# A change to a kernel

A Trainium2 kernel in raw Bass. Each change is traced through the code before it is run; then its result is given, and at the end why.

## The inputs

From the reference program:

~~~python
D_MODEL = 1024
BATCH = 1
SEQ = 256
DEPTH = 2
MLA_HEADS = 8
MLA_Q_LORA = 256
MLA_KV_LORA = 128
MLA_NOPE = 64
MLA_ROPE = 32
MLA_V = 64
MLA_WIDTH = MLA_HEADS * MLA_V
DIFF_HEADS = 4
DIFF_HEAD_DIM = 64
DIFF_WIDTH = DIFF_HEADS * 2 * DIFF_HEAD_DIM
DIFF_ROT = DIFF_HEAD_DIM // 4
ROPE_THETA = 500000.0
Q_BLOCK = 128
DEEPNORM_ALPHA = (2 * DEPTH) ** 0.25
DEEPNORM_BETA = (8 * DEPTH) ** -0.25
LN_EPS = 1e-5
RMS_EPS = 1e-6
IN_SPLITS = (MLA_Q_LORA, MLA_KV_LORA, MLA_ROPE, MLA_WIDTH,
             DIFF_WIDTH, DIFF_WIDTH, DIFF_WIDTH, DIFF_WIDTH, 2 * D_MODEL)
IN_COLS = sum(IN_SPLITS)
GRID_W = 64
CTX_LEN = 256
N_MIXERS = 2
N_HEADS = 16
N_KV_HEADS = 4
HEAD_DIM = 64
GROUP = N_HEADS // N_KV_HEADS
Q_WIDTH = N_HEADS * HEAD_DIM
KV_WIDTH = N_KV_HEADS * HEAD_DIM
WINDOW = 128
BLOCK = 128
SPAN = BLOCK + 2 * WINDOW
ROPE_BASE = 10000.0
AXIS_DIM = HEAD_DIM // 2
FOURIER_GROUPS = 4
FOURIER_GROUP_CH = D_MODEL // FOURIER_GROUPS
D_FF = 2816
N_MOD = 9
NEG_INF = -1e30
def setup_inputs(seed=0):
    out = dict(first_inputs(seed))
    for name, value in second_inputs(seed + 1).items():
        if name != "x":
            out[name + "_2"] = value
    return out
def setup_inputs(seed=0):
    import zlib
    import numpy as np
    out = dict(_drawn_inputs(seed))
    spreads = {}
    factors = {'g_q': 8.0,
     'w_q_up': 3.138,
     'g_kv': 8.0,
     'w_kv_up': 2.707,
     'diff_lambda': 3.002,
     'g_diff': 8.0,
     'w_branch_a': 2.687,
     'b_merge': 8.0,
     'mod_b_2': 4.091,
     'attn_bqkv_2': 8.0,
     'attn_sink_2': 8.0}
    for name, (base, spread) in spreads.items():
        noise = np.random.default_rng([zlib.crc32(name.encode()), seed]).standard_normal(out[name].shape)
        drawn = base * np.exp(spread * noise) if base else spread * noise
        out[name] = __import__('jax').numpy.asarray(drawn.astype(out[name].dtype))
    for name, factor in factors.items():
        out[name] = (out[name] * factor).astype(out[name].dtype)
    return out
~~~

## The kernel

This version passes the check below. Parts that the changes do not touch are left out, as marked.

~~~python
import math
from contextlib import ExitStack, contextmanager
import numpy as np
import concourse.bass as bass
from concourse import mybir
F32 = mybir.dt.float32
F32R = mybir.dt.float32r
ACT = mybir.ActivationFunctionType
ALU = mybir.AluOpType
AX = mybir.AxisListType
P = 128
TOK = 256
NT = TOK // P
D = 1024
KD = D // P
LAYERS = 2
Q_LORA, KV_LORA, ROPE = 256, 128, 32
HEADS, NOPE, DV = 8, 64, 64
QK = NOPE + ROPE
DHEADS, DD = 4, 64
DROT = DD // 4
LOW = Q_LORA + KV_LORA + ROPE
WIDE = 4608
GATE_A, Q_D, K_D, V_D, GATE_B, GATES = 0, 512, 1024, 1536, 2048, 2560
IN_COLS = LOW + WIDE
MLA_SCALE = 1.0 / math.sqrt(QK)
DIFF_SCALE = 1.0 / math.sqrt(DD)
DEEPNORM = (2 * LAYERS) ** 0.25
LN_EPS, RMS_EPS, DIFF_EPS = 1e-5, 1e-6, 1e-5
AH, AKV, AD = 16, 4, 64
QKV = AH * AD + 2 * AKV * AD
ROPED = AH + AKV
WINDOW = 128
ATT_SCALE = AD ** -0.5
FF = 2816
FC = 256
N_FC = FF // FC
KF = FF // P
N_MOD = 9
MOD_COLS = N_MOD * KD
MOD_CHUNKS = N_MOD * D // 512
CTX_CHUNKS = 5 * D // 512 // LAYERS
FGROUPS, FCH = 4, 256
FHALF = FCH // 2 + 1
RAW_SLOTS = 5
PIECE = 1024
LOAD = 2 * PIECE
RAW_PIECES = 2 * RAW_SLOTS
SPLIT_SLOTS = 6
EARLY = 2
LEAD = SPLIT_SLOTS - 1
LAYER_PIECES = 64
MOD_RING = 2
N_GATES = 7
# ... lines 55 to 60 stand in the diff
BANKS = ACC + TURN + SCORE
ATT_SCORE = [SCORE, ACC[0:2]]
ATT_TURN = [*TURN, ACC[3]]
ATT_OUT = ACC[2]
ATT_MOVES_DVE = (4, 5, 7)
HEAD_PIECES, DIFF_PIECES = [1, 1, 1, 1, 1, 1, 1, 1], [2, 2, 2, 2]
C_LAT, C_CTX, G_Q, G_KV, G_DIFF, N_SMALL = 0, KD, 2 * KD, 2 * KD + 4, 2 * KD + 6, 2 * KD + 8
class Counts:
    def __init__(self):
        self.value, self.steps = {}, {}
    def next(self, name, n=1):
        self.value[name] = self.value.get(name, 0) + n
        self.steps[name] = self.steps.get(name, 0) + n
        return self.value[name]
    def now(self, name):
        return self.value.get(name, 0)
    @contextmanager
    def loop(self, eng, times, per):
        before, steps = dict(self.value), dict(self.steps)
        with eng.Fori(0, times) as turn:
            for name, n in per.items():
                self.value[name] = before.get(name, 0) + turn * n
            yield turn
            made = {k: v - steps.get(k, 0) for k, v in self.steps.items() if v != steps.get(k, 0)}
            assert made == {k: v for k, v in per.items() if v}, f"the loop's body makes {made}, not {per}"
        for name, n in per.items():
            self.value[name] = before.get(name, 0) + times * n
            self.steps[name] = steps.get(name, 0) + times * n
def piece_part(r, i):
    at = i % LAYER_PIECES if i < LAYERS * LAYER_PIECES else 4
    if at < 4:
        return r.rearrange("p (k n) -> p k n", k=2)[:, :, 0:LOW]
    return r[:, 0:384 if 24 <= at < 28 else 256 if 28 <= at < 32 else PIECE]
def program(nc, a, out):
    with ExitStack() as ctx:
        scope = [ctx]
        def sb(name, shape, dt=F32):
            return scope[0].enter_context(nc.sbuf_tensor(name, shape, dt))
        def sem(name):
            return ctx.enter_context(nc.semaphore(name))
        gate_vectors = nc.dram_tensor("gate_vectors", (N_GATES, D), F32).ap()
        bank = {b: ctx.enter_context(nc.psum_tensor(b, [P, 512], F32)) for b in BANKS}
        raw_scope = ExitStack()
        scope[0] = raw_scope
        raw = sb("raw", [P, RAW_SLOTS, LOAD])
        raw_scope.close()
# ... lines 107 to 115 stand in the diff
        ones = sb("ones", [P, P])
        tables = sb("tables", [P, NT, 2 * ROPE + 2 * DROT + 2 * AD])
        ln_rows = sb("ln_rows", [P, 2, D])
        cols = sb("cols", [P, N_SMALL])
        modb = sb("modb", [P, LAYERS, MOD_COLS])
        mod_lat = sb("mod_lat", [P, LAYERS, MOD_COLS])
        mod_ctx = sb("mod_ctx", [P, MOD_COLS])
        silu_c = sb("silu_c", [P, 2 * KD])
        sink = sb("sink", [P, AH])
        neg_sink = sb("neg_sink", [P, AH])
        lam_const = sb("lam_const", [P, 2 * LAYERS])
        neg_lam = sb("neg_lam", [P, LAYERS])
        diff_gain = sb("diff_gain", [P, LAYERS])
        gains = sb("gains", [P, 4])
        free = sb("free", [P, len(BANKS) + 3])
        neg_mean = sb("neg_mean", [P, NT])
        x_sum = sb("x_sum", [P, NT, 2])
        square_sum = sb("square_sum", [P, NT])
        inv_std = sb("inv_std", [P, NT, 2])
        mean_factor = sb("mean_factor", [P, 1])
        eps = sb("eps", [P, 1])
        turned = sb("turned", [P, 2, 512])
        squares = turned[:].rearrange("p s n -> p (s n)").bitcast(mybir.dt.bfloat16).rearrange("p (t n) -> p t n", t=NT)
        mla_cos, mla_sin = tables[:, :, 0:ROPE], tables[:, :, ROPE:2 * ROPE]
        o = 2 * ROPE
# ... lines 141 to 168 stand in the diff
        probsT = work[:, 2048:3072].rearrange("p (s k q) -> p s k q", s=2, k=NT)
        lam_rows = work[:, 0:LAYERS * 4 * DD]
        lam_prod = work[:, 512:512 + LAYERS * 2 * DD].rearrange("p (a d) -> p a d", d=DD)
# ... lines 172 to 217 stand in the diff
        k_twice = gated[:].rearrange("p c (t h n) -> p c t h n", t=NT, h=AKV)
        att_out = gated[:, 0, 0:2 * TOK].rearrange("p (s q) -> p s q", s=2)
        att_scale = gated[:, 0, 2 * TOK:4 * TOK].rearrange("p (s q) -> p s q", s=2)
        att_probs = att_work[:].rearrange("p (s i t n) -> p s i t n", s=2, i=2, t=NT)
        att_probsT = ctx_x[:].rearrange("p i (k t q) -> p i k t q", k=4, t=NT)
        full = {b: sem(b + "_full") for b in BANKS}
        moved = {b: sem(b + "_moved") for b in BANKS}
        raw_in = [sem(f"raw_in{s}") for s in range(RAW_SLOTS)]
        hi_ready = sem("hi_ready")
        lo_ready = sem("lo_ready")
        piece_done = sem("piece_done")
        turn_hi = sem("turn_hi")
        turn_scaled = sem("turn_scaled")
        x_in = sem("x_in")
        consts_in = sem("consts_in")
        small_in = sem("small_in")
        ln_in = sem("ln_in")
        bias_in = sem("bias_in")
        x_ready = sem("x_ready")
        mod_in = [sem(f"mod_in{s}") for s in range(MOD_RING)]
        mod_step = sem("mod_step")
        ctx_step = sem("ctx_step")
        act_step = sem("act_step")
        dve_step = sem("dve_step")
        low_sq_ready = sem("low_sq_ready")
# ... lines 243 to 263 left out
        ctx_ready = sem("ctx_ready")
        att_in = sem("att_in")
# ... lines 266 to 279 left out
        block = ctx.enter_context(nc.Block())
        @block.sync
        def _(sp):
# ... lines 283 to 289 left out
            for at, n, src in (
                (C_LAT, KD, a["c_2"].rearrange("a (k p) -> (a k) p", p=P)),
                (C_CTX, KD, a["c_ctx_2"].rearrange("(k p) -> k p", p=P)),
# ... lines 293 to 320 left out
            for l in range(LAYERS):
                halves(w_in[l, :, :, 0:LOW], LOW)
                halves(w_in[l, :, :, LOW:LOW + 512])
                def wide_chunks(at):
                    for it in range(2):
                        for u in range(2):
                            halves(w_in[l, :, :, bass.ds(it * 1024 + (LOW + at + 512 * u), 512)])
# ... lines 328 to 341 left out
            def ffn(l, j):
# ... lines 343 to 348 left out
                def down(at):
                    load(two(D), w_down[l, j, :, at, :])
                up(slice(0, FC))
                for it in range(N_FC // 2):
                    for u in range(2):
                        up(bass.ds(it * (2 * FC) + FC * (u + 1), FC))
# ... lines 355 to 357 left out
                for k in range(16, KF, 2):
# ... lines 359 to 372 left out
            for t in range(NT):
                sp.wait_ge(x_ready, NT * 4 * LAYERS + t + 1)
# ... lines 375 to 377 left out
        def _(pool):
# ... lines 379 to 393 left out
            def gate_load(mod, j, stored):
                n = c.now("gate")
                v = (3 * j + 2) * KD
                pool.wait_ge(mods_ready, stored)
                pool.dma_start(gate_vectors[n].rearrange("(k p) -> p k", p=P), mod[:, v:v + KD], allow_slow_non_contiguous=True).then_inc(gate_out, 16)
                pool.wait_ge(gate_out, 16 * c.next("gate"))
                pool.dma_start(gate_row[:], gate_vectors[n].partition_broadcast(P)).then_inc(gate_in, 16)
            pool.wait_ge(small_in, 16 * 8)
            with c.loop(pool, LAYERS, {"x": 2, "mod load": 24}) as l:
                pool.wait_ge(x_ready, c.next("x", 2))
                mod_load(0, bass.ds(l * (5 * 512), 512))
                for t in range(NT):
                    pool.dma_start(wide[:, t, GATES:GATES + 2 * D], a["b_merge"][l].partition_broadcast(P)).then_inc(bias_in, 16)
                norm_rows(a["ln_gamma"][l], a["ln_beta"][l])
                mod_load(0, bass.ds(l * (5 * 512) + 512, 512))
                mod_load(0, bass.ds(l * 512 + CTX_CHUNKS * LAYERS * 512, 512))
# ... lines 410 to 412 left out
            pool.dma_start(ctx_x[:], a["ctx_2"][0].rearrange("(t p) d -> p t d", p=P)).then_inc(ctx_in, 16)
            norm_rows(a["ln_g_2"][0, 0], a["ln_b_2"][0, 0])
            mods_of(0, 2)
            gate_load(mod_lat[:, 0, :], 0, LAYERS)
            mods_of(1, 0)
            pool.wait_ge(x_ready, c.next("x", 2))
            gate_load(mod_ctx, 0, LAYERS)
            pool.wait_ge(ctx_ready, 2)
            pool.dma_start(qkv_bias[:], a["attn_bqkv_2"][0].partition_broadcast(P)).then_inc(att_in, 16)
            pool.dma_start(band[:], a["band"].rearrange("(t p) n -> p t n", p=P)).then_inc(band_in, 16)
            norm_rows(a["ln_g_2"][0, 1], a["ln_b_2"][0, 1])
            gate_load(mod_lat[:, 0, :], 1, LAYERS)
            for u in range(AH // 2):
# ... lines 426 to 434 left out
            gate_load(mod_lat[:, 0, :], 2, LAYERS + 1)
# ... lines 436 to 438 left out
            gate_load(mod_lat[:, 1, :], 0, LAYERS + 2)
            pool.wait_ge(x_ready, c.next("x", 2))
            norm_rows(a["ln_g_2"][1, 1], a["ln_b_2"][1, 1])
            gate_load(mod_lat[:, 1, :], 1, LAYERS + 3)
            pool.wait_ge(x_ready, c.next("x", 2))
            norm_rows(a["ln_g_2"][1, 2], a["ln_b_2"][1, 2])
            gate_load(mod_lat[:, 1, :], 2, LAYERS + 4)
        @block.tensor
        def _(pe):
# ... lines 448 to 500 left out
            def project_first(banks, kept):
# ... lines 502 to 504 left out
                if kept:
                    kept_sums(KEPT_EARLY, MOD_KEPT)
                else:
                    keep_busy("score0", 11)
                for t in range(NT):
                    dst = take(banks[t])
                    for i in range(4):
# ... lines 512 to 521 left out
                        for kk in range(2):
                            k = 2 * i + kk
                            m = product(dst[:], xT_hi[:, k, t * P:t * P + P], xT_lo[:, k, t * P:t * P + P],
                                        w_hi[:, s % SPLIT_SLOTS, kk * 512:kk * 512 + 512], w_lo[:, s % RAW_PIECES, kk * 512:kk * 512 + 512],
                                        k == 0, k == KD - 1)
                        if t == NT - 1:
                            m.then_inc(piece_done, 1)
            def project_by_tile(banks):
                dst = [take(b) for b in banks]
                slots = []
                for t in range(NT):
                    for i in range(4):
# ... lines 534 to 536 left out
                        for kk in range(2):
                            k = 2 * i + kk
                            m = product(dst[t][:], xT_hi[:, k, t * P:t * P + P], xT_lo[:, k, t * P:t * P + P],
                                        w_hi[:, s % SPLIT_SLOTS, kk * 512:kk * 512 + 512], w_lo[:, s % RAW_PIECES, kk * 512:kk * 512 + 512],
                                        k == 0, k == KD - 1)
# ... lines 542 to 565 left out
            def mod_sum(ctx_too):
                pe.wait_ge(mod_step, c.next("mod", 8) + 2 * MOD_RING)
                dst = take("score1")
                for i, acc in enumerate((mod_sum_lat[:], acc_ctx[:, 1, :]) if ctx_too else (mod_sum_lat[:],)):
# ... lines 570 to 573 left out
            def kept_sums(first, last):
                if first == 0:
                    pe.wait_ge(mod_step, c.next("mod", 8 * MOD_KEPT) + 2 * MOD_RING)
                    take("score1")
                for i in range(first, last):
                    for j in range(4):
                        m = nc.tensor.matmul(bank["score1"][:, 4 * i + j:4 * i + j + SUM_COLS], mod_kept[:, i, j * P:j * P + P], ones[:, 0:SUM_COLS],
                                             start=True, stop=True)
                if last == MOD_KEPT:
# ... lines 583 to 587 left out
            for l in range(LAYERS):
# ... lines 589 to 594 left out
            for l in range(LAYERS):
                after = turn(lambda t, k: x[:, t, k * P:k * P + P], x_tile, wait=(5, 10))
                keep_busy("acc0", 5)
                def turn_latents():
                    pe.wait_ge(low_ready, c.next("low"))
                    for tiles in (range(2), range(2, 3)):
                        b = next_turn()
                        dst = take(b)
                        for i, f in enumerate(tiles):
                            for t in range(NT):
                                m = nc.tensor.transpose(dst[:, i * TOK + t * P:i * TOK + t * P + P],
                                                        low[:, t, f * P:f * P + P], ident[:])
                        m.then_inc(full[b], 1)
                project(ACC[0:2], 4, n=LOW, after=after)
# ... lines 609 to 617 left out
                for k in range(2):
                    for half in range(2):
                        s = piece()
                        for t in range(NT):
                            m = product(dst[2 * half + t][:, 0:384], cT_hi[:, k, t * P:t * P + P], cT_lo[:, k, t * P:t * P + P],
# ... lines 623 to 625 left out
                for n in range(4):
# ... lines 627 to 629 left out
                    for t in range(NT):
                        o = n % 2 * 256
                        m = product(dst[n // 2 * 2 + t][:, o:o + 256], cT_hi[:, 2, t * P:t * P + P], cT_lo[:, 2, t * P:t * P + P],
# ... lines 633 to 650 left out
                turn_heads(lambda t, h: wide[:, t, Q_D + h * P:Q_D + h * P + P], P, 2)
                turn_heads(lambda t, h: wide[:, t, K_D + h * P:K_D + h * P + P], P, 2)
                landed(*TURN)
                def scores(h):
                    b = SCORE[h % 2]
                    dst = take(b)
                    for t in range(NT):
                        m = nc.tensor.matmul(dst[:, t * TOK:t * TOK + TOK], qkT[0:QK, h, t * P:t * P + P],
                                             qkT[0:QK, HEADS + h, :], start=True, stop=True)
# ... lines 660 to 681 left out
                def gate_pieces(n):
                    for i in range(gate_at[0], gate_at[0] + n):
# ... lines 684 to 687 left out
                        for t in range(NT):
                            for kk in range(2):
                                k = i % 4 * 2 + kk
                                m = product(bank[ACC[2 + t]][:], xT_hi[:, k, t * P:t * P + P], xT_lo[:, k, t * P:t * P + P],
                                            w_hi[:, s % SPLIT_SLOTS, kk * 512:kk * 512 + 512], w_lo[:, s % RAW_PIECES, kk * 512:kk * 512 + 512],
                                            k == 0, k == KD - 1)
                        m.then_inc(piece_done, 1)
                    gate_at[0] += n
                head_values = lambda h: values(h, turned_in[h], lambda kt: v_a[:, kt, h * DV:h * DV + DV], DV)
                for h in range(HEADS):
                    ready = c.now(SCORE[h % 2]) + 1
                    if h + 1 < HEADS:
# ... lines 700 to 705 left out
                def diff_scores(h):
                    for m_ in range(2):
# ... lines 708 to 710 left out
                        for t in range(NT):
                            m = nc.tensor.matmul(dst[:, t * TOK:t * TOK + TOK], qkdT[r, h, t * P:t * P + P],
                                                 qkdT[r, DHEADS + h, :], start=True, stop=True)
                        m.then_inc(full[b], 1)
                diff_scores(0)
                head_values(HEADS - 1)
                diff_values = lambda h: values(h, turned_in[h], lambda kt: wide[:, kt, V_D + h * P:V_D + h * P + P], P)
                for h in range(DHEADS):
                    gate_pieces(DIFF_PIECES[h])
                    if h + 1 < DHEADS:
# ... lines 721 to 725 left out
                diff_values(DHEADS - 1)
                mod_sum(True)
                after = turn(lambda t, k: wide[:, t, GATE_A + k * P:GATE_A + k * P + P], groups=range(2))
                project(ACC[0:2], 2, k0=0, after=after)
                pe.wait_ge(y_ready, c.next("y"))
                after += turn(lambda t, k: wide[:, t, GATE_B + (k - 4) * P:GATE_B + (k - 4) * P + P], groups=range(2, 4))
# ... lines 732 to 737 left out
                after = turn(lambda t, k: wide[:, t, GATES + k * P:GATES + k * P + P], group_ready=merged_half)
# ... lines 739 to 742 left out
            def ffn(after, mods, then=None, kept=False, by_tile=True):
                def turn_hidden(half):
# ... lines 745 to 747 left out
                    for f in range(2):
                        for t in range(NT):
                            m = nc.tensor.transpose(dst[:, f * TOK + t * P:f * TOK + t * P + P],
                                                    hidden[:, half, t, f * P:f * P + P], ident[:])
# ... lines 752 to 766 left out
                def down(k, s, t):
                    for n in range(2):
                        m = product(dst[2 * n + t][:], hT_hi[:, k, t * P:t * P + P], hT_lo[:, k, t * P:t * P + P],
                                    w_hi[:, s % SPLIT_SLOTS, n * 512:n * 512 + 512], w_lo[:, s % RAW_PIECES, n * 512:n * 512 + 512], k == 0, k == KF - 1)
                    return m
                for k in range(KF - 4):
# ... lines 773 to 780 left out
                for t in range(NT):
                    for i in range(4):
                        if t == 0:
                            slots.append(piece())
                        m = down(KF - 4 + i, slots[i], t)
# ... lines 786 to 789 left out
                if mods:
                    kept_sums(0, KEPT_EARLY if by_tile else MOD_KEPT)
# ... lines 792 to 794 left out
            def turn_ctx_in():
                pe.wait_ge(ctx_in, 16)
                return turn(lambda t, k: ctx_x[:, t, k * P:k * P + P])
            def attention(after):
                for n in range(3):
                    if n == 2:
                        ctx_turned = turn(lambda t, k: ctx_x[:, t, k * P:k * P + P], lambda: pe.wait_ge(ctx_ready, c.next("ctx")))
                    project(ACC[0:2] if n % 2 == 0 else ACC[2:4], 4, after=after if n == 0 else None)
                project(ACC[2:4], 4, after=ctx_turned, xh=ctxT_hi, xl=ctxT_lo)
# ... lines 804 to 811 left out
                for u in range(4):
                    pairs(lambda t, i: qkv[:, t, (2 * u + i) * P:(2 * u + i) * P + P])
# ... lines 814 to 818 left out
                def scores(u):
                    for t in range(NT):
                        for i in range(2):
                            r, b = slice(i * AD, i * AD + AD), ATT_SCORE[i][t]
                            nc.tensor.matmul(take(b)[:], qT[r, u, t * P:t * P + P], kT[r, u // 2, :],
                                             start=True, stop=True).then_inc(full[b], 1)
                turned_at = {}
                def turn_probs(u):
# ... lines 827 to 839 left out
                    for t in range(NT):
                        for i in range(2):
                            m = nc.tensor.matmul(dst[i * AD:i * AD + AD, t * P:t * P + P], att_inv[:, 2 * u + i, t:t + 1].to_broadcast([P, AD]),
# ... lines 843 to 845 left out
                def values(u):
# ... lines 847 to 851 left out
                    o = AKV * AD + u // 2 * AD
                    for kt in range(4):
                        v = qkv[:, kt, AH * AD + o:AH * AD + o + AD] if kt < 2 else ctx_kv[:, kt - 2, o:o + AD]
                        for i in range(2):
                            m = nc.tensor.matmul(dst[i * AD:i * AD + AD, 0:TOK], v, att_probsT[:, i, kt, :, :].rearrange("p t q -> p (t q)"),
# ... lines 857 to 860 left out
                for u in range(AH // 2):
                    if u + 1 < AH // 2:
# ... lines 863 to 866 left out
                values(AH // 2 - 1)
                project(ACC[0:2], 4, ready=lambda i: pe.wait_ge(out_split, 2 * i + 2))
                project_by_tile(ACC[2:4])
            def fourier():
                after = [turn_tile(0)]
                kept_sums(KEPT_EARLY, MOD_KEPT)
                pe.wait_ge(dft_in, 32)
                for t in range(NT):
                    for g in range(FGROUPS):
                        if t == 0 and g == FGROUPS - 1:
# ... lines 877 to 882 left out
                        for k in range(2):
                            m = nc.tensor.matmul(dst[:, 0:2 * FHALF], xmT[:, 2 * g + k, t * P:t * P + P], dft_ch[:, k, :], start=k == 0, stop=k == 1)
# ... lines 885 to 887 left out
                for g in range(FGROUPS):
                    b = turn_bank(g)
                    dst = take(b)
                    for j in range(2):
                        for t in range(NT):
                            for i in range(2):
                                wave = i * (1 + j) * TOK
                                m = nc.tensor.matmul(dst[:, j * TOK:j * TOK + TOK], spectrum[:, t, g, i * FHALF + j:i * FHALF + j + P],
# ... lines 896 to 910 left out
        def _(act):
# ... lines 912 to 951 left out
            nc.scalar.activation(modb[:].rearrange("p l v -> p (l v)"), filled(b)[:, 0:LAYERS * MOD_COLS],
# ... lines 953 to 955 left out
            nc.scalar.activation(silu_c[:], cols[:, 0:2 * KD], ACT.Silu).then_inc(moved[b], 1)
            act.wait_ge(lam_ready, 1)
            nc.scalar.activation(lam_sum[:], lam_sum[:], ACT.Exp).then_inc(lam_exp, 1)
# ... lines 959 to 961 left out
            def norm_root(x=x, ahead=LEAD, then=None):
                if ahead:
                    split(EARLY)
                for t in range(NT):
# ... lines 966 to 968 left out
                    nc.scalar.activation(inv_std[:, t, 0:1], square_sum[:, t:t + 1], ACT.Sqrt, bias=eps[:], scale=1.0 / D).then_inc(std_ready, 1)
# ... lines 970 to 976 left out
            for l in range(LAYERS):
# ... lines 978 to 987 left out
                chunk(ACC[0:2], lambda t: low[:, t, :])
                chunk(ACC[2:4], lambda t: wide[:, t, GATE_A:GATE_A + 512], ACT.Silu)
                nc.scalar.preload_act_table(ACT.Sqrt)
                act.wait_ge(moved["acc3"], c.next("acc3 moved") + 1)
                for t in range(NT):
                    nc.scalar.activation(work[:, t * 512:t * 512 + Q_LORA], low[:, t, 0:Q_LORA], ACT.Square,
                                         accum_out=low_sq[:, t:t + 1])
                    m = nc.scalar.activation(work[:, t * 512 + Q_LORA:t * 512 + 384], low[:, t, Q_LORA:Q_LORA + KV_LORA], ACT.Square,
                                             accum_out=low_sq[:, 2 + t:3 + t])
                m.then_inc(low_sq_ready, 1)
                inverse_root(low_var, "low_var", low_inv[:], low_std)
                for n in range(4):
# ... lines 1000 to 1002 left out
                    chunk(ACC[n % 2 * 2:n % 2 * 2 + 2], lambda t: wide[:, t, Q_D + 512 * n:Q_D + 512 * n + 512],
# ... lines 1004 to 1013 left out
                for half in range(2):
                    for t in range(NT):
                        b = ACC[2 * half + t]
                        kv = bank[b][:].rearrange("p (h n) -> p h n", n=NOPE + DV)
                        nc.scalar.activation(k_a[:, t, 4 * half:4 * half + 4, 0:NOPE], kv[:, :, 0:NOPE], ACT.Copy)
                        nc.scalar.activation(v_a[:, t, half * 256:half * 256 + 256].rearrange("p (h n) -> p h n", n=DV),
                                             kv[:, :, NOPE:NOPE + DV], ACT.Copy).then_inc(moved[b], 1)
                c.next("acc3 moved", 4)
                for u in range(12):
                    b = next_turn()
                    if u % 2 == 0:
                        dst, width = (qkT[0:QK, 2 * u:2 * u + 2, :], QK) if u < 8 else (qkdT[:, 2 * (u - 8):2 * (u - 8) + 2, :], P)
# ... lines 1026 to 1030 left out
                def exps(b, p, h, m_, scale):
                    c.next(b)
                    for t in range(NT):
                        m = nc.scalar.activation(p[:, t * TOK:t * TOK + TOK], bank[b][:, t * TOK:t * TOK + TOK], ACT.Exp,
                                                 bias=neg_max[:, h, 2 * m_ + t:2 * m_ + t + 1], scale=scale,
                                                 accum_out=row_sum[:, h, 2 * m_ + t:2 * m_ + t + 1])
# ... lines 1037 to 1044 left out
                for h in range(HEADS):
                    c.next(ACC[h % 2])
                    split(HEAD_PIECES[h])
                    if h + 1 < HEADS:
# ... lines 1049 to 1055 left out
                def diff_squares(h):
                    src = filled(ACC[h % 2])
                    for t in range(NT):
                        m = nc.scalar.activation(turned[:, h % 2, t * P:t * P + P], src[:, t * P:t * P + P], ACT.Square,
                                                 accum_out=diff_sq[:, NT * h + t:NT * h + t + 1])
                    m.then_inc(diff_sq_ready, 1)
                diff_exps(0)
                for h in range(DHEADS):
                    split(DIFF_PIECES[h])
                    move_probs(h)
                    if h + 1 < DHEADS:
# ... lines 1067 to 1070 left out
                    gate = wide[:, :, GATES + h * 512:GATES + h * 512 + 512]
# ... lines 1072 to 1074 left out
                diff_squares(DHEADS - 1)
                turn_plain(xT_hi, range(2))
                nc.scalar.preload_act_table(ACT.Sqrt)
                inverse_root(diff_var, "diff_var", diff_inv[:], diff_std)
# ... lines 1079 to 1087 left out
            def turn_modulated(mod, j):
                act.wait_ge(moved["score1"], c.now("score1") + 1)
                scale, shift = (3 * j + 1) * KD, 3 * j * KD
# ... lines 1091 to 1093 left out
            def turn_tile(mod, j, t):
                act.wait_ge(moved["score1"], c.now("score1") + 1)
                for half in range(2):
                    g = 2 * t + half
                    src, place = filled(turn_bank(g)), places[(g + 2) % 4]
                    for i in range(4):
                        at, k = slice(i * P, i * P + P), 4 * half + i
                        scale, shift = ((3 * j + i) * KD + k for i in (1, 0))
                        m = nc.scalar.activation(place[:, at], src[:, at], ACT.Identity, bias=mod[:, shift:shift + 1], scale=mod[:, scale:scale + 1])
                    m.then_inc(turn_scaled, 1)
            def ffn(src, mods, then=None, end=(LEAD, None), early=0):
                def chunk(half, n=4):
                    split(n)
                    products(4)
                    for t in range(NT):
                        nc.scalar.activation(silu_g[:, half, t, :], bank[ACC[2 * half + t]][:, FC:2 * FC], ACT.Silu).then_inc(silu_done, 1)
                def turn_hidden(k):
                    src = filled(next_turn())
                    nc.scalar.activation(hT_hi[:, k, :].rearrange("p k n -> p (k n)"), src[:], ACT.Copy).then_inc(turn_hi, 1)
# ... lines 1113 to 1118 left out
                turn_hidden(slice(KF - 2, KF))
# ... lines 1120 to 1123 left out
                split(KF - 5 - LEAD)
                c.next("piece", KF)
# ... lines 1126 to 1128 left out
            def attention(end):
# ... lines 1130 to 1133 left out
                for u in range(8):
                    b = next_turn()
                    if u not in ATT_MOVES_DVE:
                        dst = qT[:, 2 * u:2 * u + 2, :] if u < 4 else kT[:, u % 2 * 2:u % 2 * 2 + 2, (u - 4) // 2 * TOK:(u - 4) // 2 * TOK + TOK]
# ... lines 1138 to 1140 left out
                def exps(h):
                    act.wait_ge(max_ready, c.next("max"))
                    for t in range(NT):
                        p = att_probs[:, h // 2 % 2, h % 2, t, :]
                        nc.scalar.activation(p, p, ACT.Exp, bias=att_neg[:, h, t:t + 1], scale=ATT_SCALE, accum_out=att_sum[:, h, t:t + 1])
                    nc.scalar.activation(sink_exp[:, h, :], att_neg[:, h, :], ACT.Exp, bias=sink[:, h:h + 1]).then_inc(exps_ready, 1)
# ... lines 1147 to 1155 left out
                for u in range(AH // 2):
                    if u + 1 < AH // 2:
                        exps(2 * u + 2)
                    move_probs(u, 0)
                    if u + 1 < AH // 2:
# ... lines 1161 to 1163 left out
                c.next(ATT_OUT, AH // 2)
                for b in SCORE + ACC[0:2]:
                    c.next(b, AH // 2)
# ... lines 1167 to 1170 left out
            def fourier(end):
                for g in range(4):
                    c.next(turn_bank(g))
                for t in range(NT):
                    for g in range(FGROUPS):
                        b = ACC[g]
                        if g % 2 == 0:
                            nc.scalar.activation(spectrum[:, t, g, :], filled(b)[:, 0:2 * FHALF], ACT.Copy).then_inc(moved[b], 1)
# ... lines 1179 to 1193 left out
            ffn(ctx_x, True, (mod_lat[:, 0, :], 1))
# ... lines 1195 to 1203 left out
        def _(dve):
# ... lines 1205 to 1213 left out
            nc.vector.memset(mean_factor[:], -1.0 / D)
# ... lines 1215 to 1269 left out
            nc.vector.reduce_sum(lam_sum[:], lam_prod, axis=AX.X).then_inc(lam_ready, 1)
            nc.vector.tensor_scalar(neg_sink[:], sink[:], -1.0, None, ALU.mult)
            dve.wait_ge(lam_exp, 1)
            e = lam_sum[:].rearrange("p (l a) -> p l a", a=2)
            step(nc.vector.tensor_tensor(neg_lam[:], e[:, :, 1], e[:, :, 0], ALU.subtract))
            step(nc.vector.tensor_tensor(neg_lam[:], neg_lam[:], lam_const[:, 0:LAYERS], ALU.subtract))
# ... lines 1276 to 1279 left out
            for j in range(3):
                v = modb[:, :, (3 * j + 1) * KD:(3 * j + 2) * KD]
                m = nc.vector.tensor_scalar(v, v, 1.0, None, ALU.add)
            step(nc.vector.tensor_tensor(diff_gain[:], cols[:, G_DIFF:G_DIFF + LAYERS], lam_const[:, LAYERS:2 * LAYERS], ALU.mult))
# ... lines 1284 to 1302 left out
            def mod_feature(k, ctx_too, into=mod_sum_lat[:]):
# ... lines 1304 to 1307 left out
                for run, end, done, name, at, free_at in ((acc_ctx[:, 0, :], acc_ctx[:, 1, :], ctx_step, "mod_ctx", C_CTX, 1),
# ... lines 1309 to 1315 left out
                    else:
                        m = nc.vector.scalar_tensor_tensor(out=end if k == KD - 1 else run, in0=w, scalar=by, in1=run, op0=ALU.mult, op1=ALU.add)
                    c.next(name)
                    m.then_inc(done, 1)
            def split_and_mod(n, features, ctx_too=False, into=mod_sum_lat[:]):
# ... lines 1321 to 1333 left out
            def kept_store(l, j):
                at = slice(3 * j * KD, 3 * j * KD + 4 * MOD_KEPT)
                nc.vector.tensor_tensor(mod_lat[:, l, at], filled("score1")[:, 0:4 * MOD_KEPT], modb[:, l, at], ALU.add).then_inc(moved["score1"], 1)
                mods_stored()
            split(EARLY + 1)
            for l in range(LAYERS):
# ... lines 1340 to 1344 left out
                dve.wait_ge(low_sq_ready, c.next("low_sq"))
                nc.vector.tensor_scalar(low_inv[:, 0:2], low_sq[:, 0:2], 1.0 / Q_LORA, RMS_EPS, ALU.mult, ALU.add)
                nc.vector.tensor_scalar(low_inv[:, 2:4], low_sq[:, 2:4], 1.0 / KV_LORA, RMS_EPS, ALU.mult, ALU.add).then_inc(low_var, 1)
                for t in range(NT):
                    m = rotate(low[:, t, LOW - ROPE:LOW].unsqueeze(1), 1, mla_cos[:, t, :], mla_sin[:, t, :], ROPE // 2)
                    step(m)
                dve.wait_ge(low_std, c.next("low_std"))
                step(nc.vector.reciprocal(low_inv[:], low_inv[:]))
                for t in range(NT):
                    nc.vector.tensor_scalar(low[:, t, 0:Q_LORA], low[:, t, 0:Q_LORA], low_inv[:, t:t + 1], None, ALU.mult)
# ... lines 1355 to 1398 left out
                def maxima(h, banks, scale):
# ... lines 1400 to 1405 left out
                    nc.vector.tensor_scalar(neg_max[:, h, 0:n], row_max[:, h, 0:n], -scale, None, ALU.mult).then_inc(max_ready, 1)
# ... lines 1407 to 1438 left out
                def gate_diff_values(h):
                    dve.wait_ge(diff_sq_ready, c.next("diff_sq"))
# ... lines 1441 to 1467 left out
                nc.vector.tensor_scalar(diff_inv[:], diff_sq[:], 1.0 / (2 * DD), DIFF_EPS, ALU.mult, ALU.add).then_inc(diff_var, 1)
# ... lines 1469 to 1509 left out
                def update(t):
                    if t == 0:
                        dve.wait_ge(first_done, c.next("first"))
# ... lines 1513 to 1552 left out
            def post_norm(x, ready, factor, last_pieces, rows=32, first_half=None, last=False, **splits):
# ... lines 1554 to 1571 left out
                def update(t):
                    if t == 0:
                        dve.wait_ge(first_done, c.next("first"))
# ... lines 1575 to 1585 left out
            def ffn(x, ready, mod, j, mods=None, rows=32, then=False, end={}, early=0):
                def chunk(half, features=(), n=4, into=None):
# ... lines 1588 to 1591 left out
                    for t in range(NT):
                        b = ACC[2 * half + t]
                        dve.wait_ge(silu_done, c.next("silu_done"))
                        nc.vector.tensor_tensor(hidden[:, half, t, :], bank[b][:, 0:FC], silu_g[:, half, t, :], ALU.mult).then_inc(moved[b], 1)
                def turn_hidden(k):
# ... lines 1597 to 1600 left out
                    nc.vector.tensor_tensor(sl(hT_lo), bank[b][:], sl(hT_hi).bitcast(F32), ALU.subtract).then_inc(moved[b], 1)
# ... lines 1602 to 1619 left out
            def attention():
# ... lines 1621 to 1636 left out
                for n in range(3):
# ... lines 1638 to 1649 left out
                    for t in range(NT):
                        b = ACC[(0 if n % 2 == 0 else 2) + t]
                        nc.vector.tensor_tensor(qkv[:, t, n * 512:n * 512 + 512], bank[b][:], qkv_bias[:, n * 512:n * 512 + 512], ALU.add).then_inc(moved[b], 1)
# ... lines 1653 to 1662 left out
                for t in range(NT):
                    b = ACC[2 + t]
                    nc.vector.tensor_tensor(ctx_kv[:, t, :], bank[b][:], qkv_bias[:, AH * AD:], ALU.add).then_inc(moved[b], 1)
# ... lines 1666 to 1677 left out
                def maxima(h):
                    for t in range(NT):
                        b = ATT_SCORE[h % 2][t]
                        nc.vector.tensor_tensor_reduce(out=att_probs[:, h // 2 % 2, h % 2, t, :], in0=filled(b)[:], in1=band[:, t, :], scale=1.0,
                                                       scalar=-3.0e38, op0=ALU.add, op1=ALU.max, accum_out=att_max[:, h, t:t + 1]).then_inc(moved[b], 1)
# ... lines 1683 to 1686 left out
                    nc.vector.tensor_scalar(att_neg[:, h, :], att_max[:, h, :], -ATT_SCALE, neg_sink[:, h:h + 1], ALU.mult, ALU.min).then_inc(max_ready, 1)
                def inverse(h):
                    dve.wait_ge(exps_ready, c.next("exps"))
                    step(nc.vector.tensor_tensor(att_inv[:, h, :], att_sum[:, h, :], sink_exp[:, h, :], ALU.add))
                    nc.vector.reciprocal(att_inv[:, h, :], att_inv[:, h, :]).then_inc(inv_ready, 1)
# ... lines 1692 to 1719 left out
            def fourier():
                for t in range(NT):
                    for g in range(FGROUPS):
# ... lines 1723 to 1725 left out
                        if g % 2:
                            nc.vector.tensor_copy(spectrum[:, t, g, :], filled(b)[:, 0:2 * FHALF]).then_inc(moved[b], 1)
# ... lines 1728 to 1753 left out
def shape_constants():
# ... lines 1755 to 1760 left out
    band = np.concatenate([np.where(near, 0.0, -1e30), np.zeros((TOK, TOK))], 1)
# ... lines 1762 to 1789 left out
~~~

## The check

Each version is built for the chip and then run in the instruction-level simulator with its race detector on. The run must end, and the outputs must be finite and agree with the reference within bounds. A version can fail by a data race, a semaphore race, a deadlock, NaN or inf, wrong values, a read of memory that it has not written, or a refusal by the build. The simulator fills memory that was never written with NaN and refuses most reads of bytes that still belong to an earlier tile.

## Change 1, to the kernel above

~~~diff
--- before.py
+++ after.py
@@ -55,6 +55,7 @@
 MOD_KEPT = 3 * D // 512
 KEPT_EARLY = 2
 SUM_COLS = 48
+ROOM = 23600
 ACC = ["acc0", "acc1", "acc2", "acc3"]
 TURN = ["turn0", "turn1"]
 SCORE = ["score0", "score1"]
@@ -107,9 +108,77 @@
         scope[0] = ctx
         w_lo = sb("w_lo", [P, RAW_PIECES, PIECE], F32R)
         w_hi = sb("w_hi", [P, SPLIT_SLOTS, PIECE], F32R)
-        x = sb("x", [P, NT, D])
         xT_hi = sb("xT_hi", [P, KD, TOK], F32R)
         xT_lo = sb("xT_lo", [P, KD, TOK], F32R)
+        first = ExitStack()
+        scope[0] = first
+        cT_hi = sb("cT_hi", [P, 3, TOK], F32R)
+        cT_lo = sb("cT_lo", [P, 3, TOK], F32R)
+        low = sb("low", [P, NT, LOW])
+        wide = sb("wide", [P, NT, WIDE])
+        work = sb("work", [P, 3072])
+        v_a = sb("v_a", [P, NT, HEADS * DV])
+        qkT = sb("qkT", [P, 2 * HEADS, TOK])
+        qkdT = sb("qkdT", [P, 2 * DHEADS, TOK])
+        lam_sum = sb("lam_sum", [P, LAYERS * 2])
+        low_sq = sb("low_sq", [P, 4])
+        low_inv = sb("low_inv", [P, 4])
+        row_max = sb("row_max", [P, HEADS, 4])
+        neg_max = sb("neg_max", [P, HEADS, 4])
+        row_sum = sb("row_sum", [P, HEADS, 4])
+        row_inv = sb("row_inv", [P, HEADS, 4])
+        diff_sq = sb("diff_sq", [P, DHEADS * NT])
+        diff_inv = sb("diff_inv", [P, DHEADS * NT])
+        mod_sum_lat = sb("mod_sum_lat", [P, 512])
+        acc_ctx = sb("acc_ctx", [P, 2, 512])
+        first.close()
+        scope[0] = ctx
+        second = ExitStack()
+        scope[0] = second
+        ffn_scope = second.enter_context(ExitStack())
+        scope[0] = ffn_scope
+        hT_hi = sb("hT_hi", [P, KF, TOK], F32R)
+        hT_lo = sb("hT_lo", [P, KF, TOK], F32R)
+        silu_g = sb("silu_g", [P, 2, NT, FC])
+        hidden = sb("hidden", [P, 2, NT, FC])
+        mod_kept = sb("mod_kept", [P, MOD_KEPT, 512])
+        ffn_scope.close()
+        att_scope = second.enter_context(ExitStack())
+        scope[0] = att_scope
+        ctx_scope = att_scope.enter_context(ExitStack())
+        scope[0] = ctx_scope
+        ctxT_hi = sb("ctxT_hi", [P, KD, TOK], F32R)
+        ctxT_lo = sb("ctxT_lo", [P, KD, TOK], F32R)
+        ctx_scope.close()
+        scope[0] = att_scope
+        qT = sb("qT", [P, AH // 2, TOK])
+        kT = sb("kT", [P, AKV, 2 * TOK])
+        band = sb("band", [P, NT, 2 * TOK])
+        att_work = sb("att_work", [P, 8 * 512])
+        att_max = sb("att_max", [P, AH, NT])
+        att_neg = sb("att_neg", [P, AH, NT])
+        att_sum = sb("att_sum", [P, AH, NT])
+        att_inv = sb("att_inv", [P, AH, NT])
+        sink_exp = sb("sink_exp", [P, AH, NT])
+        qkv = sb("qkv", [P, NT, QKV])
+        ctx_kv = sb("ctx_kv", [P, NT, 2 * AKV * AD])
+        qkv_bias = sb("qkv_bias", [P, QKV])
+        att_scope.close()
+        scope[0] = second.enter_context(ExitStack())
+        xmT = sb("xmT", [P, KD, TOK])
+        spectrum = sb("spectrum", [P, NT, FGROUPS, 2 * FHALF])
+        scope[0].close()
+        scope[0] = second
+        sb("ffn_room", [P, 2 * KF * TOK + 4 * NT * FC + MOD_KEPT * 512])
+        ctx_area = sb("ctx_area", [P, 2 * 2 * FHALF + NT * 3 * TOK + 12])
+        ctx_x = ctx_area[:, 0:NT * D].rearrange("p (t n) -> p t n", t=NT)
+        gate_row = sb("gate_row", [P, D])
+        turned_more = sb("turned_more", [P, 2, 512])
+        gated = sb("gated", [P, NT, D])
+        second.close()
+        scope[0] = ctx
+        sb("stage_room", [P, ROOM])
+        x = sb("x", [P, NT, D])
         mod_raw = sb("mod_raw", [P, MOD_RING, 2, 512])
         mod_run = sb("mod_run", [P, 512])
         ident = sb("ident", [P, P])
@@ -141,28 +210,6 @@
         diff_cos, diff_sin = tables[:, :, o:o + DROT], tables[:, :, o + DROT:o + 2 * DROT]
         o += 2 * DROT
         ax_cos, ax_sin = tables[:, :, o:o + AD], tables[:, :, o + AD:o + 2 * AD]
-        first = ExitStack()
-        scope[0] = first
-        low = sb("low", [P, NT, LOW])
-        wide = sb("wide", [P, NT, WIDE])
-        work = sb("work", [P, 3072])
-        v_a = sb("v_a", [P, NT, HEADS * DV])
-        qkT = sb("qkT", [P, 2 * HEADS, TOK])
-        qkdT = sb("qkdT", [P, 2 * DHEADS, TOK])
-        cT_hi = sb("cT_hi", [P, 3, TOK], F32R)
-        cT_lo = sb("cT_lo", [P, 3, TOK], F32R)
-        lam_sum = sb("lam_sum", [P, LAYERS * 2])
-        low_sq = sb("low_sq", [P, 4])
-        low_inv = sb("low_inv", [P, 4])
-        row_max = sb("row_max", [P, HEADS, 4])
-        neg_max = sb("neg_max", [P, HEADS, 4])
-        row_sum = sb("row_sum", [P, HEADS, 4])
-        row_inv = sb("row_inv", [P, HEADS, 4])
-        diff_sq = sb("diff_sq", [P, DHEADS * NT])
-        diff_inv = sb("diff_inv", [P, DHEADS * NT])
-        mod_sum_lat = sb("mod_sum_lat", [P, 512])
-        acc_ctx = sb("acc_ctx", [P, 2, 512])
-        first.close()
         q_a = work[:, 0:1536].rearrange("p (t n) -> p t n", t=NT)
         k_a = work[:, 1536:3072].rearrange("p (t h n) -> p t h n", t=NT, h=HEADS)
         probs = work[:, 0:2048].rearrange("p (s n) -> p s n", s=4)
@@ -172,46 +219,6 @@
         modb_rows = work[0:MOD_COLS, 1024:1024 + LAYERS * P].rearrange("p (l n) -> p l n", l=LAYERS)
         small_rows = work[0:N_SMALL, 1536:1536 + P]
         rot = turned[:, 0:2, 0:HEADS * ROPE]
-        second = ExitStack()
-        scope[0] = second
-        ctx_area = sb("ctx_area", [P, 2 * 2 * FHALF + NT * 3 * TOK + 12])
-        ctx_x = ctx_area[:, 0:NT * D].rearrange("p (t n) -> p t n", t=NT)
-        gate_row = sb("gate_row", [P, D])
-        turned_more = sb("turned_more", [P, 2, 512])
-        gated = sb("gated", [P, NT, D])
-        ffn_scope = second.enter_context(ExitStack())
-        scope[0] = ffn_scope
-        hT_hi = sb("hT_hi", [P, KF, TOK], F32R)
-        hT_lo = sb("hT_lo", [P, KF, TOK], F32R)
-        silu_g = sb("silu_g", [P, 2, NT, FC])
-        hidden = sb("hidden", [P, 2, NT, FC])
-        mod_kept = sb("mod_kept", [P, MOD_KEPT, 512])
-        ffn_scope.close()
-        att_scope = second.enter_context(ExitStack())
-        scope[0] = att_scope
-        qkv = sb("qkv", [P, NT, QKV])
-        ctx_kv = sb("ctx_kv", [P, NT, 2 * AKV * AD])
-        qkv_bias = sb("qkv_bias", [P, QKV])
-        ctx_scope = att_scope.enter_context(ExitStack())
-        scope[0] = ctx_scope
-        ctxT_hi = sb("ctxT_hi", [P, KD, TOK], F32R)
-        ctxT_lo = sb("ctxT_lo", [P, KD, TOK], F32R)
-        ctx_scope.close()
-        scope[0] = att_scope
-        qT = sb("qT", [P, AH // 2, TOK])
-        kT = sb("kT", [P, AKV, 2 * TOK])
-        band = sb("band", [P, NT, 2 * TOK])
-        att_work = sb("att_work", [P, 8 * 512])
-        att_max = sb("att_max", [P, AH, NT])
-        att_neg = sb("att_neg", [P, AH, NT])
-        att_sum = sb("att_sum", [P, AH, NT])
-        att_inv = sb("att_inv", [P, AH, NT])
-        sink_exp = sb("sink_exp", [P, AH, NT])
-        att_scope.close()
-        scope[0] = second
-        xmT = sb("xmT", [P, KD, TOK])
-        spectrum = sb("spectrum", [P, NT, FGROUPS, 2 * FHALF])
-        second.close()
         dft_ch = ctx_area[:, 0:4 * FHALF].rearrange("p (k n) -> p k n", k=2)
         dft_tok = ctx_area[:, 4 * FHALF:4 * FHALF + NT * 3 * TOK].rearrange("p (k n) -> p k n", k=NT)
         places = [turned[:, 0, :], turned[:, 1, :], turned_more[:, 0, :], turned_more[:, 1, :]]
~~~

### Trace

1. Hunks in order.
- Hunk 1 adds `ROOM = 23600`.
- Hunk 2 removes `x` from before `xT_hi` and places the `first` and `second` scopes directly after `xT_lo`. It moves `cT_hi`/`cT_lo` to the front of `first` and puts the ffn, attention and Fourier scopes at the base of `second`. It adds `ffn_room` and `stage_room`, then `x`.
- Hunk 3 removes the old `first` scope.
- Hunk 4 removes the old `second` scope.
- No instruction, wait, semaphore or PSUM bank changes. Only SBUF addresses and overlaps move.

2. Old layout, in words from the stage base, with closed scopes reused as `raw_scope.close()` implies.
- First: low 0–832, wide 832–10048, work 10048–13120, v_a –14144, qkT –18240, qkdT –20288, cT –21824, small tiles 156 words –21980, mod_sum_lat –22492, acc_ctx –23516.
- Second: ctx_area (516+1536+12 = 2064) 0–2064, gate_row –3088, turned_more –4112, gated –6160.
- ffn: hT_hi 6160–11792, hT_lo –17424, silu_g –18448, hidden –19472, mod_kept –22544.
- Attention: qkv 6160–9232, ctx_kv –10256, qkv_bias –11792, qT –13840, kT –15888 (ctxT over both), band –16912, att_work –21008, five small tiles –21168.
- Fourier: xmT 6160–8208, spectrum –10272.

3. New layout.
- First: cT 0–1536, low –2368, wide –11584, work –14656, v_a –15680, qkT –19776, qkdT –21824; the tail is as before, ending at 23516.
- ffn: hT_hi 0–5632, hT_lo –11264, silu_g –12288, hidden –13312, mod_kept –16384.
- `ffn_room` = 11264+2048+3072 = 16384, equal to the ffn span. Then ctx_area 16384–18448, gate_row –19472, turned_more –20496, gated –22544.
- Attention: qT 0–2048, kT –4096, band –5120, att_work –9216, small –9376, qkv –12448, ctx_kv –13472, qkv_bias –15008.
- Fourier: xmT 0–2048, spectrum –4112.

4. Does `stage_room` cover both stages? It spans 23600 against 23516 and 22544, so `x`, `mod_raw` and the constants lie above. The 84-word margin holds against 32-byte padding, since only the three 4-word tiles pad, by 12 words in total. Growth over the old peak is at most 336 bytes per partition. The build's exact limit is not printed.

5. Do overlaps inside `second` change class? Attention ends at 15008 and Fourier at 4112, both below 16384, so ctx_area, gate_row, turned_more and gated stay clear, as before. ctxT still covers exactly qT and kT. Attention and Fourier still lie inside the ffn span, but the partners differ.

6. ffn to attention, early writes.
- `pool.wait_ge(ctx_ready, 2)` precedes the `qkv_bias` and `band` loads. Old qkv_bias covered hT_hi and band covered hT_lo. New band (4096–5120) covers hT_hi, whose last readers are the context ffn's `down` products, which finish before the norm that raises ctx_ready.
- New qkv_bias (13472–15008) covers `mod_kept` (13312–16384). The old attention span reached mod_kept (19472 onward) only through att_work and the small tiles, which are written after attention's first projections.

7. Who reads mod_kept at that point? The context ffn is `ffn(ctx_x, True, (mod_lat[:, 0, :], 1))`, so mods is true. TensorE runs `if mods: kept_sums(0, KEPT_EARLY if by_tile else MOD_KEPT)`, with MOD_KEPT = 6 and KEPT_EARLY = 2.
- With the default `by_tile=True`, rows 2–5 (14336–16384) would be read later and overlap qkv_bias on 14336–15008.
- `attention(after)` holds no `kept_sums` call. `kept_sums(KEPT_EARLY, MOD_KEPT)` is printed only in `project_first` (used by the ffn's `kept`) and in `fourier`.
- So the ffn before attention must sum all six rows itself, which is the `by_tile` false branch. The call line is left out.

8. Are those sums ordered before the load? The matmuls follow the last `down` product in TensorE order. The norm that raises ctx_ready needs only the ACC banks from `down`, so that path alone does not order them.
- The path through `kept_store` does: it reads `filled("score1")`, and `mods_stored()` follows.
- `gate_load(mod_lat[:, 0, :], 1, LAYERS)` waits only on LAYERS, and the next load of j = 2 waits on LAYERS + 1. Attention's scale and shift for j = 1 come from kept data, and `turn_tile` waits on `moved["score1"]`.
- The pool's only printed wait before the load is ctx_ready ≥ 2. Where `kept_store` stands against ctx_ready on VectorE is left out.
- The printed lines give no edge from the mod_kept reads to this DMA.

9. First to second. `ctx_x` moves from low/wide to qkT. Its load follows the pool's layer loop, and the wait before it is left out. Old, it covered `low` and GATE_A columns, which the late `turn` of GATE_A reads, later than the qkT scores, so that wait covers qkT too. `gated` now covers mod_sum_lat (21980–22492), whose last reader is `mod_sum(True)`, before the layer ends. hT over wide and `gate_row` over qkT are written after a norm of x.

10. ffn to Fourier. `kept_sums(KEPT_EARLY, MOD_KEPT)` reads 14336–16384, and xmT and spectrum end at 4112, so they are clear.

11. Weighing. Space and initialisation look sound. The new exposure is the GpSimd DMA into `qkv_bias` over `mod_kept`, gated only by ctx_ready, against TensorE's `kept_sums` reads issued after the products that feed that norm. A data race is the expected first failure.

Verdict before the run: it fails with a data race (chance of passing: 35 in 100).

### Result

The version failed with a data race.

~~~text
RaceCondition: Single-core race (core 0)
WRITE(qkv_bias) without proper synchronization with prior op READ(mod_kept) which is PE instruction #3797, but this WRITE is only synchronized with PE instructions through #3795. The current op is SDMA packets on SWDGE queue 0 (qPoolDynamic) engines 0,1,2,3,4,5,6,7,8,9,10,11,12,13,14,15 (#113 on engine 0).
Prior Instruction I-5930 :  PE Matmult out=[dt.float32@score1_set+1:[[512, 128], [1, 48]]] in=[dt.float32@ones_set:[[128, 128], [1, 48]], dt.float32@mod_kept_set+128:[[3072, 128], [1, 128]]] start_tensor_calc=True stop_tensor_calc=True tile_size=(128, 128) tile_position=(0, 0) 
Current Instruction I-1186 :  PL DMACopy wait:S[ctx_ready]>=2 out=[dt.float32@qkv_bias_set:[[1536, 128], [1, 1536]]] in=[dt.float32@in_attn_bqkv_2_set:[[0, 128], [1, 1536]]] queue=qPoolDynamic mode=Copy oob_is_err=True cce_op=AluOpType.bypass single_packet=False ant_dge_precooked=False  update:S[att_in]+=16
~~~

## Trying a fix

Step 8 found it: PE #3797 reads `mod_kept` +128, words 13440–13568, overlapping `qkv_bias` from 13472; `ctx_ready` covers PE only through #3795. `qkv_bias` must cover words whose readers precede that norm, as `hT_lo` does; this restores the old safety without delaying the load.

~~~diff
--- before.py
+++ after.py
@@ -161,7 +161,7 @@
         att_inv = sb("att_inv", [P, AH, NT])
         sink_exp = sb("sink_exp", [P, AH, NT])
+        qkv_bias = sb("qkv_bias", [P, QKV])
         qkv = sb("qkv", [P, NT, QKV])
         ctx_kv = sb("ctx_kv", [P, NT, 2 * AKV * AD])
-        qkv_bias = sb("qkv_bias", [P, QKV])
         att_scope.close()
         scope[0] = second.enter_context(ExitStack())
~~~

`qkv_bias` moves to 9376–10912, inside `hT_lo`, whose readers are the `down` products. `qkv` takes 10912–13984 and `ctx_kv` 13984–15008. Both now cover `mod_kept`, but VectorE writes them from banks filled by TensorE projections issued after `kept_sums`. The total stays 15008. The remaining risk is a later overlap, between attention and the next ffn or in Fourier, that the first race kept from showing; the printed order makes that unlikely. Chance of passing: 85 in 100.

The patched version passed the check.

The run confirms that moving `qkv_bias` over `hT_lo` ends the reported race and that no other failure follows in the simulator; the patched version was not run on a chip. The patch cures the fault by placement, gives up nothing of the change and adds no wait. The try's claims about the norm that raises `ctx_ready` and about the projections issued after `kept_sums` rest in part on left-out lines; for these the run is the evidence. "`qkv_bias` must cover words whose readers precede that norm" is too strong: a wait before the load that covers the `kept_sums` reads would also order them.

## Why change 1 failed

The Trainium skill ("Trainium Architecture — The Big Picture") gives the rule: engines run in parallel and synchronize only through semaphores. Before the change `qkv_bias` (10256–11792) lay over `hT_hi`, last read by the `down` products that precede `kept_sums`.

A chip is exposed too: if the DMA lands first, bias values enter the modulation sums. How often that happens on a chip is not run.

The trace in hindsight. Steps 6 and 8 decided it: `qkv_bias` lies over `mod_kept`, and the last wait before its load is on `ctx_ready`. The result settles step 8's doubt: no unprinted edge through `kept_store` orders those reads.

Step 4's "only the three 4-word tiles pad" assumed an unprinted padding rule.

Step 7's "must sum all six rows itself" rested on a left-out call line and is unneeded, since the reported read is row 0, issued in either branch. Step 8 is false on "Attention's scale and shift for j = 1 come from kept data": `kept_store` writes shift, scale and gate of one j together, the gate load for layer 0, j = 1 waits only on LAYERS, and the four later counts belong to (0, 2), (1, 0), (1, 1) and (1, 2). Step 8 also overstates "only printed wait": the pool waits on `x_ready`, `mods_ready` and `gate_out` earlier, though by the message none of them reaches past #3795. Step 9's wait before the `ctx_x` load was guessed. The patched version keeps the layout that step 9 discusses.

To carry over. When scopes are reordered so that tiles alias new partners, list for each write, early DMA loads first, the tiles it now covers. Check that its waits, or an order through other engines, place it after every earlier access to those words, including matmuls issued after the one the wait depends on.
